# A change to a kernel

A Trainium2 kernel in Tile. Each change is traced through the code before it is run; then its result is given, and at the end why.

## The inputs

From the reference program:

~~~python
D_MODEL = 1024
BATCH = 1
SEQ = 256
DEPTH = 2
N_MIXERS = 2
N_A = (DEPTH + 1) // 2
N_B = DEPTH // 2
CHUNK = 128
A_WIDTH = D_MODEL
A_GROUPS = 8
A_GROUP_DIM = A_WIDTH // A_GROUPS
N_HEADS = 8
HEAD_DIM = D_MODEL // N_HEADS // 2
V_HEAD_DIM = 2 * HEAD_DIM
QK_WIDTH = N_HEADS * 2 * HEAD_DIM
V_WIDTH = N_HEADS * V_HEAD_DIM
Q_BLOCK = 128
ROT_DIM = HEAD_DIM // 4
ROPE_THETA = 500000.0
D_FF = 4 * D_MODEL
PLE_DIM = 256
MAX_POS_OFFSET = 4096
RMS_EPS = 1e-6
LN_EPS = 1e-5
SUBLN_EPS = 1e-5
DEPTH_2 = 1
RET_HEADS = 4
RET_DK = 128
RET_DV = 256
RET_CHUNK = 128
SWA_HEADS = 8
SWA_KV_HEADS = 2
SWA_DH = 64
WINDOW = 128
D_FF_2 = 4 * D_MODEL
EPS = 1e-6
RET_QK = RET_HEADS * RET_DK
RET_V = RET_HEADS * RET_DV
SWA_Q = SWA_HEADS * SWA_DH
SWA_KV = SWA_KV_HEADS * SWA_DH
IN_SPLITS = (RET_QK, RET_QK, RET_V, RET_V, SWA_Q, SWA_KV, SWA_KV, D_MODEL, D_MODEL)
D_IN = sum(IN_SPLITS)
SPLIT_IDX = tuple(int(i) for i in np.cumsum(IN_SPLITS)[:-1])
_drawn_inputs = setup_inputs
def setup_inputs(seed=0):
    out = dict(first_inputs(seed))
    for name, value in second_inputs(seed + 1).items():
        if name != "x":
            out[name + "_2"] = value
    return out
def setup_inputs(seed=0):
    import zlib
    import numpy as np
    out = dict(_drawn_inputs(seed))
    spreads = {}
    factors = {'g_ple_pre': 4.175,
     'a_ln_g': 3.058,
     'a_ln_b': 7.265,
     'ple_b_gate': 8.0,
     'pre_mix_norm_2': 4.161,
     'sinks_2': 14.173,
     'post_mix_norm_2': 21.217,
     'pre_mlp_norm_2': 68.428,
     'post_mlp_norm_2': 99.488}
    for name, (base, spread) in spreads.items():
        noise = np.random.default_rng([zlib.crc32(name.encode()), seed]).standard_normal(out[name].shape)
        drawn = base * np.exp(spread * noise) if base else spread * noise
        out[name] = __import__('jax').numpy.asarray(drawn.astype(out[name].dtype))
    for name, factor in factors.items():
        out[name] = (out[name] * factor).astype(out[name].dtype)
    return out
~~~

## The kernel

This version passes the check below. Parts that the changes do not touch are left out, as marked.

~~~python
from contextlib import ExitStack
import numpy as np
import concourse.bass as bass
import concourse.tile as tile
from concourse import mybir
from concourse._compat import with_exitstack
F32 = mybir.dt.float32
F32R = mybir.dt.float32r
BF16 = mybir.dt.bfloat16
I32 = mybir.dt.int32
AF = mybir.ActivationFunctionType
ALU = mybir.AluOpType
AX = mybir.AxisListType
PSUM = bass.MemoryType.PSUM
P = 128
D = 1024
KT = D // P
DFF = 4 * D
NJ = DFF // 512
LAMBDA_INIT = 0.8 - 0.6 * float(np.exp(-0.3))
TWO_PI = 2.0 * np.pi
C_GAIN = 0
C_SUBLN = 64
C_BS = 65
C_SINK = 73
C_LAM = 81
C_N = 337
K_ID = 0
K_CM = 128
K_FRQ = 256
K_N = 264
V_LNG, V_LNB, V_MIX0, V_FFN0, V_BG0, V_PLE0, V_MIX1, V_FFN1, V_BG1, V_PLE1, V_MIX2, V_FFN2 = range(12)
STREAM = []
N_OLD = 2
def _add(name, gain, n=8, w=1024):
    for u in range(n):
        STREAM.append((name, u, w, gain))
def _ffn(l):
    for j in range(N_OLD):
        STREAM.extend((f"up{l}", 4 * j + i, 512, None) for i in range(4))
    for j in range(N_OLD, NJ):
        STREAM.extend((f"upt{l}", 4 * j + i, 128, None) for i in range(4))
        STREAM.extend((f"down{l}", 4 * (j - N_OLD) + i, 1024, None) for i in range(4))
    for j in range(NJ - N_OLD, NJ):
        STREAM.extend((f"down{l}", 4 * j + i, 1024, None) for i in range(4))
_add("g_v", 0)
# ... lines 47 to 60 left out
_add("kv_s", 6, 2, 256)
_add("v_r", 6)
_add("g_r", 6)
_add("gate_r", 6)
_add("gate_s", 6)
_add("ret_out", None)
_add("swa_out", None, 4)
_add("out2", None)
_ffn(2)
N_UNITS = len(STREAM)
N_RAW, N_HI, N_LO = 5, 12, 12
SPLIT_AHEAD = 11
LEAD = 7
EPI_WAIT = 5
PRIO = 300
LAG, GAP = 2, (2, 3)
PIECE_A, PIECE_D = 1024, 512
POOL_TS = True
RB_WAIT = 4
B_WAIT = 1
N_WARM = 12
HOOK_X, HOOK_REST = 7, 11
L_QK, L_FROM, L_STEP, L_O = 3, 2, 1, 8
N_G4, N_F2, N_VEC = 10, 9, 2
@with_exitstack
def tile_blocks(ctx: ExitStack, tc: tile.TileContext, stream, cols_d, consts_d, vecs_d,
                x_d, xT_d, pT_d, wsT_d, pos_d, dec_d, bias_d, out_d, upto=99):
    nc = tc.nc
    cp = ctx.enter_context(tc.tile_pool(name="cp", bufs=1))
    wp = ctx.enter_context(tc.tile_pool(name="wp", bufs=3))
    gp = ctx.enter_context(tc.tile_pool(name="gp", bufs=N_G4))
    sp = ctx.enter_context(tc.tile_pool(name="sp", bufs=2))
    mp = ctx.enter_context(tc.tile_pool(name="mp", bufs=2))
    pa = ctx.enter_context(tc.tile_pool(name="pa", bufs=4, space=PSUM))
    pm = ctx.enter_context(tc.tile_pool(name="pm", bufs=4, space=PSUM))
    def g4(shape, dt=F32, name="g4"):
        return gp.tile(shape, dt, tag="g4", name=name)
    def f2(shape, dt=F32, name="f2"):
        return sp.tile(shape, dt, tag="f2", name=name, bufs=N_F2)
    def small(shape, name):
        return mp.tile(shape, F32, tag=name, name=name, bufs=3)
    def new_acc(n=2):
        return [pa.tile([P, 512], F32, tag="acc", name="acc") for _ in range(n)]
    def misc(shape=(P, 512), dt=F32):
        return pm.tile(list(shape), dt, tag="misc", name="misc")
    raw_t, hi_t, lo_t = {}, {}, {}
    hooks = {}
    state = {"dma": 0, "split": 0}
    def load_unit(u):
        t = wp.tile([P, 1024], F32, tag="raw", name="raw", bufs=N_RAW)
        nc.sync.dma_start(t, stream[u])
        raw_t[u] = t
    def split_unit(u):
        name, idx, w, gain = STREAM[u]
        raw = raw_t.pop(u)
        hi = wp.tile([P, 1024], F32R, tag="hi", name="hi", bufs=N_HI)
        lo = wp.tile([P, 1024], F32R, tag="lo", name="lo", bufs=N_LO)
        if gain is None:
            w = 1024
        nk = 1024 // w
        pa_, pd = min(w, PIECE_A), min(w, PIECE_D)
        for i in range(nk):
            c = None if gain is None or gain == "subln" else C_GAIN + gain * KT + (idx * nk + i) % KT
            g = sg if gain == "subln" else None if c is None else cols[:, c:c + 1]
            for x in range(i * w, (i + 1) * w, pa_):
                s = slice(x, x + pa_)
                nc.scalar.activation(hi[:, s], raw[:, s], AF.Copy, scale=1.0 if g is None else g)
            for x in range(i * w, (i + 1) * w, pd):
                s = slice(x, x + pd)
# ... lines 130 to 134 left out
        hi_t[u], lo_t[u] = hi, lo
    def pump(u):
        while state["split"] <= min(u + SPLIT_AHEAD, N_UNITS - 1):
            while state["dma"] <= min(state["split"] + N_RAW - 1, N_UNITS - 1):
                if state["dma"] in hooks:
                    hooks.pop(state["dma"])()
                load_unit(state["dma"])
                state["dma"] += 1
            split_unit(state["split"])
            state["split"] += 1
# ... lines 145 to 147 left out
        def __init__(self, gen):
            self.gen, self.due, self.done = gen, 0, False
        def step(self):
            try:
                with tc.high_priority(offset=PRIO):
                    self.due = clock["now"] + (next(self.gen) or 0)
            except StopIteration:
                self.done = True
    def spawn(gen):
        t = Task(gen)
        t.step()
        if not t.done:
            tasks.append(t)
        return t
    def later(gen, ticks):
        t = Task(gen)
        t.due = clock["now"] + ticks
        tasks.append(t)
        return t
    def tick():
        clock["now"] += 1
        for t in list(tasks):
            while not t.done and t.due <= clock["now"]:
                t.step()
            if t.done:
                tasks.remove(t)
    def finish(t):
        while not t.done:
            t.step()
        if t in tasks:
            tasks.remove(t)
    xh0, xl0 = {}, {}
    h = {}
    cols = cp.tile([P, C_N], F32, name="cols")
    consts = cp.tile([P, K_N], F32, name="consts")
# ... lines 183 to 190 left out
    ones = cp.tile([P, P], F32, name="ones")
    nc.vector.memset(ones, 1.0)
    warm = cp.tile([P, 512], BF16, name="warm")
    nc.vector.memset(warm, 0.0)
    for _ in range(N_WARM):
        pw = misc()
        nc.tensor.matmul(pw, warm[:, :P], warm, start=True, stop=True)
    for hf in range(2):
        h[hf] = cp.tile([P, D], F32, name=f"h{hf}")
    mhalf = cp.tile([P, 8], F32, name="mhalf")
    nc.gpsimd.memset(mhalf, -0.5)
    ident = consts[:, K_ID:K_ID + P]
    cmask = consts[:, K_CM:K_CM + P]
    sg = cp.tile([P, 1], F32, name="sg")
    nc.vector.tensor_scalar_mul(sg, cols[:, C_SUBLN:C_SUBLN + 1], 1.0 - LAMBDA_INIT)
    junk = cp.tile([P, 2, 512], BF16, name="junk")
    def vec(i):
        t = sp.tile([P, D], F32, tag="vec", name="vec", bufs=N_VEC)
        nc.sync.dma_start(t, vecs_d[i].partition_broadcast(P))
        return t
    def split_act(src, hi, lo):
        nc.scalar.activation(hi, src, AF.Copy)
        nc.vector.tensor_tensor(out=lo, in0=src, in1=hi.bitcast(F32), op=ALU.subtract)
    def rsqrt_mean(ss, n, eps, name, w=1):
        t = small([P, w], name + "v")
        nc.vector.tensor_scalar(t, ss, 1.0 / n, eps, op0=ALU.mult, op1=ALU.add)
        r = small([P, w], name)
        nc.gpsimd.tensor_tensor(out=r, in0=t, in1=mhalf[:, :w], op=ALU.pow)
        return r
    def sumsq(src, name):
        ss = small([P, 2], name)
        for c in range(2):
            nc.scalar.activation(junk[:, c, :], src[c], AF.Square, scale=1.0 / 32.0, accum_out=ss[:, c:c + 1])
        return ss
    def rsqrt_2(ss, eps, name):
        t = small([P, 1], name + "v")
        (nc.gpsimd if POOL_TS else nc.vector).tensor_scalar(t, ss[:, 0:1], ss[:, 1:2], eps, op0=ALU.add, op1=ALU.add)
        r = small([P, 1], name)
        nc.gpsimd.tensor_tensor(out=r, in0=t, in1=mhalf[:, :1], op=ALU.pow)
        return r
    def halves(t):
        v = t.rearrange("p (c n) -> p c n", c=2) if len(t.shape) == 2 else t
        return [v[:, c, :] for c in range(2)]
    def by_k(t):
        return lambda k: t[:, k, :]
    rs = {}
    xs = {}
    ready = {}
    def in_two(part):
        for _ in part(0):
            pass
        t = later(part(1), B_WAIT)
        def need(k):
            if k >= 4 and not t.done:
                finish(t)
        return need
    def transposed_split(src, hf, n=KT):
        hi = g4([P, n, P], F32R, "xh") if n == KT else f2([P, n, P], F32R, "uh")
        lo = g4([P, n, P], F32R, "xl") if n == KT else f2([P, n, P], F32R, "ul")
        def part(b):
            pt = misc([P, 4, P])
            for i in range(4):
                k = 4 * b + i
                nc.tensor.transpose(pt[:, i, :], src[:, k * P:(k + 1) * P], ident)
            split_act(pt, hi[:, 4 * b:4 * b + 4, :], lo[:, 4 * b:4 * b + 4, :])
            yield 0
        if n == 4:
            for _ in part(0):
                pass
            return by_k(hi), by_k(lo)
        need = in_two(part)
        def get(t):
            def f(k):
                need(k)
                return t[:, k, :]
            return f
        return get(hi), get(lo)
    for hf in range(2):
        hi = g4([P, KT, P], F32R, "xh")
        lo = g4([P, KT, P], F32R, "xl")
# ... lines 271 to 273 left out
        xs[hf] = (by_k(hi), by_k(lo))
    def load_x():
        for hf in range(2):
            nc.sync.dma_start(h[hf], x_d[hf * P:(hf + 1) * P, :])
            rs[hf] = rsqrt_2(sumsq(halves(h[hf]), "ss"), 1e-6, "rstd")
    base = {"u": 0}
    def mm3(acc, xh, xl, wh, wl, start, stop):
        for a, w in zip(acc, wh):
            nc.tensor.matmul(a, xh, w, start=start, stop=False)
        for a, w in zip(acc, wl):
            nc.tensor.matmul(a, xh, w, start=False, stop=False)
        for a, w in zip(acc, wh):
            nc.tensor.matmul(a, xl, w, start=False, stop=stop)
    def product(us, acc, x, k0, first, last, w=1024):
        nk = 1024 // w
        step = min(w, 512)
        nc_ = w // step
        ks = [(u, i, k0 + n * nk + i) for n, u in enumerate(us) for i in range(nk)]
        def part(cs, u, i, k, start, stop):
            ss = [slice(i * w + c * step, i * w + (c + 1) * step) for c in cs]
            mm3([acc[c] for c in cs], x[0](k), x[1](k),
                [hi_t[u][:, s] for s in ss], [lo_t[u][:, s] for s in ss], start, stop)
# ... lines 296 to 305 left out
    def run_units(steps, lead_max=None):
        ends = np.cumsum([n for n, _ in steps])
        u0, n_all = base["u"], int(ends[-1])
        at = [0, 0]
        def step(hf):
            i = at[hf]
            n, f = steps[i]
            b = u0 + int(ends[i]) - n
            for u in range(b, b + n):
                pump(u)
            if i == 0 and hf in ready:
                finish(ready.pop(hf))
            f(list(range(b, b + n)), hf)
            if hf == 1:
                for u in range(b, b + n):
                    del hi_t[u], lo_t[u]
            at[hf] += 1
        def pos(hf):
            return int(ends[at[hf] - 1]) if at[hf] else 0
        while at[1] < len(steps):
            lead = LEAD if lead_max is None else lead_max(pos(1)) if callable(lead_max) else lead_max
            if at[0] < len(steps) and pos(0) < pos(1) + max(lead, 1):
                step(0)
            else:
                step(1)
        base["u"] += n_all
    def group(done, x=None, n=8, w=1024):
        accs = {}
        nk = 1024 // w
        def make(i, m):
            def f(us, hf):
                if i == 0:
                    accs[hf] = new_acc(2 if w == 1024 else 1)
                acc = accs[hf]
                if w == 256:
                    acc = [acc[0][:, :256]]
                product(us, acc, x(hf) if x else xs[hf], i * nk, i == 0, i + m == n, w)
                if i + m == n:
                    with tc.high_priority(offset=PRIO):
                        done(hf, accs.pop(hf))
            return m, f
        return [make(i, 1) for i in range(n - 2)] + [make(n - 2, 2)]
    def to_next(hf, wait):
        def gen():
            rs[hf] = rsqrt_2(sumsq(halves(h[hf]), "ss"), 1e-6, "rstd")
            yield wait
            xs[hf] = transposed_split(h[hf], hf)
        return gen()
    def add_normed(hf, src, gvec, last=False):
        hv, gv = halves(h[hf]), halves(gvec)
        ss = small([P, 2], "ssp")
        ts = []
        for c in range(2):
            nc.scalar.activation(junk[:, c, :], src[c], AF.Square, scale=1.0 / 32.0, accum_out=ss[:, c:c + 1])
            t = f2([P, 512], F32, "t")
            nc.vector.tensor_tensor(out=t, in0=src[c], in1=gv[c], op=ALU.mult)
            ts.append(t)
        r = rsqrt_2(ss, 1e-6, "rstdp")
        for c in range(2):
            nc.vector.scalar_tensor_tensor(out=hv[c], in0=ts[c], scalar=r, in1=hv[c], op0=ALU.mult, op1=ALU.add)
            if last:
                (nc.sync, nc.scalar)[c].dma_start(out_d[hf * P:(hf + 1) * P, c * 512:(c + 1) * 512], hv[c])
    xf = {}
    rb = {}
    def to_ffn(hf, gain, wait):
        def gen():
            rs[hf] = rsqrt_2(sumsq(halves(h[hf]), "ss"), 1e-6, "rstd")
            yield wait
            if hf == 0:
                xf["x"] = [[g4([P, 4, 2, P], F32R, f"xf{n}") for _ in range(2)] for n in "hl"]
            (h0, h1), (l0, l1) = xf["x"]
            his, los = (h0, h1), (l0, l1)
            def part(b):
                pt = misc([P, 4, P])
                for i in range(4):
                    k = 4 * b + i
                    nc.tensor.transpose(pt[:, i, :], h[hf][:, k * P:(k + 1) * P], ident)
                c = C_GAIN + gain * KT + 4 * b
                t = f2([P, 4, P], F32, "xg")
                nc.vector.tensor_tensor(out=t, in0=pt, in1=cols[:, c:c + 4].unsqueeze(2).to_broadcast([P, 4, P]),
                                        op=ALU.mult)
                split_act(t, his[b][:, :, hf, :], los[b][:, :, hf, :])
                yield 0
            need = in_two(part)
            def get(ts):
                def f(k):
                    need(k)
                    return ts[k // 4][:, k % 4, hf, :]
                return f
            xs[hf] = get(his), get(los)
            rbt[hf] = later(rstd_row(hf), RB_WAIT)
        return gen()
    def rstd_row(hf):
        if hf == 0:
            rb["t"] = mp.tile([P, 256], F32, tag="rb", name="rb", bufs=1)
        dg = mp.tile([P, P], F32, tag="dg", name="dg", bufs=1)
        nc.vector.tensor_scalar_mul(dg, ident, rs[hf])
        pb = misc()
        nc.tensor.matmul(pb[:, :P], ones, dg, start=True, stop=True)
        nc.scalar.activation(rb["t"][:, hf * P:(hf + 1) * P], pb[:, :P], AF.Copy)
        yield 0
    def epilogue(gvec, gain=None):
        def done(hf, acc):
            add_normed(hf, acc, gvec())
            if gain is None:
                ready[hf] = spawn(to_next(hf, EPI_WAIT))
            else:
                ready[hf] = spawn(to_ffn(hf, gain, EPI_WAIT))
        return done
    rbt = {}
    def preload(func, src):
        t = small([P, 1], "pre")
        nc.scalar.activation(t, src, func)
    class Vec:
        def __init__(self, i):
            self.i, self.t = i, None
        def __call__(self):
            if self.t is None:
                self.t = vec(self.i)
            return self.t
    def stop_here(level):
        if upto > level:
            return False
        for hf in range(2):
            if hf in ready:
                finish(ready.pop(hf))
            nc.sync.dma_start(out_d[hf * P:(hf + 1) * P, :], h[hf])
        return True
    pTs, pp = {}, {}
    def load_p(l):
        r = f2([P, 2, 256], F32, "pr")
        nc.sync.dma_start(r, pT_d[l])
        hi = f2([P, 2, 256], F32R, "ph")
        lo = f2([P, 2, 256], F32R, "pl")
        split_act(r, hi, lo)
        pTs[l] = (hi, lo)
    def proj(l):
        def f(us, hf):
            s = slice(hf * P, (hf + 1) * P)
            acc = new_acc()
            product(us, acc, (by_k(pTs[l][0][:, :, s]), by_k(pTs[l][1][:, :, s])), 0, True, True)
            t = pp[hf] = g4([P, 2, 512], F32, "pp")
            for c in range(2):
                nc.scalar.activation(t[:, c, :], acc[c], AF.Copy)
        return [(2, f)]
    lng, lnb = Vec(V_LNG), Vec(V_LNB)
    ws = {}
    def load_rest():
        lng(), lnb()
        wsT = ws[0] = g4([P, 8, P], F32, "wsT")
        nc.sync.dma_start(wsT, wsT_d)
        nc.gpsimd.affine_select(out=wsT, in_=wsT, compare_op=ALU.is_ge, fill=0.0, base=0,
                                channel_multiplier=-1, pattern=[[0, 8], [1, P]])
        nc.sync.dma_start(consts, consts_d)
# ... lines 460 to 462 left out
    def v_done(hf, acc):
        def gen():
            v = g4([P, 2, 512], F32, "gv")
            for c in range(2):
                nc.scalar.activation(v[:, c, :], acc[c], AF.Gelu_apprx_tanh, scale=rs[hf])
            st = small([P, 2, 6], "bst")
            for c in range(2):
                nc.vector.bn_stats(st[:, c, :], v[:, c, :])
            mv = small([P, 2], "bmv")
            nc.vector.bn_aggr(mv, st)
            r = rsqrt_mean(mv[:, 1:2], 1, 1e-5, "lnr")
            for c in range(2):
                nc.vector.tensor_scalar(v[:, c, :], v[:, c, :], mv[:, 0:1], r, op0=ALU.subtract, op1=ALU.mult)
            lg = lng().rearrange("p (c n) -> p c n", c=2)
            lb = lnb().rearrange("p (c n) -> p c n", c=2)
            for c in range(2):
                nc.vector.tensor_tensor(out=v[:, c, :], in0=v[:, c, :], in1=lg[:, c, :], op=ALU.mult)
                nc.vector.tensor_tensor(out=v[:, c, :], in0=v[:, c, :], in1=lb[:, c, :], op=ALU.add)
            yield 7
            vf = v.rearrange("p c n -> p (c n)")
            s = g4([P, 8, P], F32, "s")
            for b in range(2):
                ps = misc([P, 4, P])
                for i in range(4):
                    g = 4 * b + i
                    nc.tensor.matmul(ps[:, i, :], ws[0][:, g, :], vf[:, g * P:(g + 1) * P], start=True, stop=True)
                bs = cols[:, C_BS + 4 * b:C_BS + 4 * b + 4].unsqueeze(2).to_broadcast([P, 4, P])
                nc.vector.tensor_tensor(out=s[:, 4 * b:4 * b + 4, :], in0=ps, in1=bs, op=ALU.add)
            s_ps[hf] = s
        s_task[hf] = spawn(gen())
    def u_done(hf, acc):
        def gen():
            u = g4([P, 2, 512], F32, "gu")
            for c in range(2):
                nc.scalar.activation(u[:, c, :], acc[c], AF.Gelu_apprx_tanh, scale=rs[hf])
            finish(s_task[hf])
            s = s_ps.pop(hf).rearrange("p (c g) n -> p c (g n)", c=2)
            for c in range(2):
                nc.vector.tensor_tensor(out=u[:, c, :], in0=u[:, c, :], in1=s[:, c, :], op=ALU.mult)
            yield EPI_WAIT - 1
            yT[hf] = transposed_split(u.rearrange("p c n -> p (c n)"), hf)
        ready[hf] = spawn(gen())
    mix0 = Vec(V_MIX0)
    load_p(0)
    run_units(group(v_done) + group(u_done) + proj(0), lambda n: min(LEAD, 2 + n // 2))
    mix0()
    run_units(group(epilogue(mix0, 1), x=lambda hf: yT[hf]))
    if stop_here(0):
        return
    def ffn(l, done):
        accs, ups, uts = {}, {}, {}
        def up_done(j, hf, ps):
            def gen():
                t = f2([P, 512], F32, "ut")
                nc.scalar.activation(t, ps, AF.Relu, scale=rs[hf])
                nc.vector.tensor_tensor(out=t, in0=t, in1=t, op=ALU.mult)
                yield 4
                uts[hf, j] = transposed_split(t, hf, 4)
            ups[hf, j] = spawn(gen())
        def up_old(j, i):
            def f(us, hf):
                if i == 0:
                    accs["u", hf] = misc()
                ps = accs["u", hf]
                product(us, [ps], xs[hf], 2 * i, i == 0, i == 3, 512)
                if i == 3:
                    up_done(j, hf, ps)
            return 1, f
        def down(j, i, m=1):
            def f(us, hf):
                if (hf, j) in ups:
                    finish(ups[hf, j])
                if j == 0 and i == 0:
                    accs[hf] = new_acc()
                last = j == NJ - 1 and i + m == 4
                product(us, accs[hf], uts[hf, j], i, j == 0 and i == 0, last)
                if last:
                    with tc.high_priority(offset=PRIO):
                        done(hf, accs[hf])
            return m, f
        def up_new(j, i):
            u = base["u"]
            pump(u)
            (h0, h1), (l0, l1) = xf["x"]
            if i == 0:
                ut[j] = [g4([P, 4, 256], F32R, f"ut{n}") for n in "hl"]
                for hf in range(2):
                    uts[hf, j] = tuple((lambda k, t=t, hf=hf: t[:, k, hf * P:(hf + 1) * P]) for t in ut[j])
            if i % 2 == 0:
                accs["n"] = misc([P, 2, 256])
            ps = accs["n"]
            out = ps[:, i % 2, :]
            for k in range(KT):
                s = slice(k * P, (k + 1) * P)
                xh = (h0, h1)[k // 4][:, k % 4].rearrange("p h t -> p (h t)")
                xl = (l0, l1)[k // 4][:, k % 4].rearrange("p h t -> p (h t)")
                nc.tensor.matmul(out, hi_t[u][:, s], xh, start=k == 0, stop=False)
                nc.tensor.matmul(out, hi_t[u][:, s], xl, start=False, stop=False)
                nc.tensor.matmul(out, lo_t[u][:, s], xh, start=False, stop=k == KT - 1)
                if k % 4 == 3:
                    tick()
            del hi_t[u], lo_t[u]
            base["u"] += 1
            if i % 2 == 1:
                t = f2([P, 2, 256], F32, "tt")
                r = rb["t"].unsqueeze(1).to_broadcast([P, 2, 256])
                nc.vector.scalar_tensor_tensor(out=t, in0=ps, scalar=0.0, in1=r, op0=ALU.max, op1=ALU.mult)
                nc.scalar.activation(t, t, AF.Square)
                b = slice(i - 1, i + 1)
                split_act(t, ut[j][0][:, b, :], ut[j][1][:, b, :])
        ut = {}
        run_units([up_old(j, i) for j in range(N_OLD) for i in range(4)])
        for j in range(N_OLD, NJ):
            if j == N_OLD:
                for hf in range(2):
                    finish(rbt[hf])
            for i in range(4):
                up_new(j, i)
            run_units([down(j - N_OLD, i) for i in range(4)], 0)
        tail = [down(j, i) for j in range(NJ - N_OLD, NJ) for i in range(4)]
        run_units(tail[:-2] + [down(NJ - 1, 2, 2)])
    def ple(l, gvec):
        bg = Vec(V_BG0 if l == 0 else V_BG1)
        bg(), gvec()
        def done(hf, acc):
            z = halves(g4([P, 2, 512], F32, "z"))
            b = halves(bg())
            q = halves(pp[hf])
            for c in range(2):
                nc.vector.scalar_tensor_tensor(out=z[c], in0=acc[c], scalar=rs[hf], in1=b[c],
                                               op0=ALU.mult, op1=ALU.add)
                nc.scalar.activation(z[c], z[c], AF.Sigmoid)
                nc.vector.tensor_tensor(out=z[c], in0=z[c], in1=q[c], op=ALU.mult)
            add_normed(hf, z, gvec())
            ready[hf] = spawn(to_next(hf, EPI_WAIT))
            if hf == 1:
                preload(AF.Exp, rs[1])
        preload(AF.Sigmoid, rs[0])
        run_units(group(done))
    pos = mp.tile([P, 2], I32, tag="pos", name="pos", bufs=1)
    nc.sync.dma_start(pos, pos_d)
    ang = mp.tile([P, 2, 8], F32, tag="ang", name="ang", bufs=1)
    posf = mp.tile([P, 2], F32, tag="posf", name="posf", bufs=1)
    nc.vector.tensor_copy(posf, pos)
    for hf in range(2):
        nc.vector.tensor_scalar_mul(ang[:, hf, :], consts[:, K_FRQ:K_FRQ + 8], posf[:, hf:hf + 1])
    kk = mp.tile([P, 2, 8], F32, tag="kk", name="kk", bufs=1)
# ... lines 610 to 616 left out
    for c in (c1, c2, c3):
        nc.vector.scalar_tensor_tensor(out=ang, in0=kk, scalar=-c, in1=ang, op0=ALU.mult, op1=ALU.add)
    lim = 3.1415925
    sin = mp.tile([P, 2, 8], F32, tag="sin", name="sin", bufs=1)
    cos = mp.tile([P, 2, 8], F32, tag="cos", name="cos", bufs=1)
    nc.vector.tensor_scalar(cos, ang, float(np.pi / 2), None, op0=ALU.add)
    wrap = mp.tile([P, 2, 8], F32, tag="kk", name="wrap", bufs=1)
    nc.vector.tensor_scalar(wrap, cos, lim, -TWO_PI, op0=ALU.is_gt, op1=ALU.mult)
    nc.vector.tensor_tensor(out=cos, in0=cos, in1=wrap, op=ALU.add)
    for t, src in ((cos, cos), (sin, ang)):
        nc.vector.tensor_scalar(t, src, lim, -lim, op0=ALU.min, op1=ALU.max)
        nc.scalar.activation(t, t, AF.Sin)
    lam2 = mp.tile([P, 2, 64], F32, tag="lam2", name="lam2", bufs=1)
    lamv = cols[:, C_LAM:C_LAM + 256].rearrange("p (c q d) -> p c q d", c=2, q=2)
    nc.vector.tensor_tensor(out=lam2, in0=lamv[:, :, 0, :], in1=lamv[:, :, 1, :], op=ALU.mult)
    lams = mp.tile([P, 2], F32, tag="lams", name="lams", bufs=1)
    nc.vector.tensor_reduce(out=lams, in_=lam2, axis=AX.X, op=ALU.add)
    nc.scalar.activation(lams, lams, AF.Exp)
    neglam = mp.tile([P, 1], F32, tag="neglam", name="neglam", bufs=1)
    nc.vector.tensor_tensor(out=neglam, in0=lams[:, 1:2], in1=lams[:, 0:1], op=ALU.subtract)
    nc.vector.tensor_scalar_add(neglam, neglam, -LAMBDA_INIT)
    ffn0v = Vec(V_FFN0)
    ffn0v()
    ffn(0, epilogue(ffn0v))
    if stop_here(1):
        return
    ple(0, Vec(V_PLE0))
    if stop_here(2):
        return
    kT = {}
    qT, v_t, tsk, oT = {}, {}, {}, {}
    pend = {}
    def evac_rot(hf, acc):
        t = g4([P, 2, 512], F32, "nat")
        for c in range(2):
            nc.scalar.activation(t[:, c, :], acc[c], AF.Copy, scale=rs[hf])
        r = t.rearrange("p c (g d) -> p (c g) d", d=64)
        xr = r[:, :, 0:16].rearrange("p g (s f) -> p g s f", s=2)
        m = sp.tile([P, 16, 2, 8], F32, tag="rot", name="rot", bufs=2)
        sb = sin[:, hf, :].unsqueeze(1).unsqueeze(1).to_broadcast([P, 16, 2, 8])
        cb = cos[:, hf, :].unsqueeze(1).unsqueeze(1).to_broadcast([P, 16, 2, 8])
        nc.vector.tensor_tensor(out=m, in0=xr, in1=sb, op=ALU.mult)
        nc.vector.tensor_tensor(out=xr, in0=xr, in1=cb, op=ALU.mult)
        nc.vector.tensor_tensor(out=xr[:, :, 0, :], in0=xr[:, :, 0, :], in1=m[:, :, 1, :], op=ALU.subtract)
        nc.vector.tensor_tensor(out=xr[:, :, 1, :], in0=xr[:, :, 1, :], in1=m[:, :, 0, :], op=ALU.add)
        return t.rearrange("p c n -> p (c n)")
    def plain_T(src, dst, n=8, eng=None):
        for b in range((n + 3) // 4):
            w = min(4, n - 4 * b)
            pt = misc([P, 4, P])
            for i in range(w):
                k = 4 * b + i
                nc.tensor.transpose(pt[:, i, :], src[:, k * P:(k + 1) * P], ident)
            nc.scalar.activation(dst[:, 4 * b:4 * b + w, :], pt[:, :w, :], AF.Copy)
    def k_done(hf, acc):
        def gen():
            t = evac_rot(hf, acc)
            if hf == 0:
                load_p(1)
            yield 4
            kT[hf] = g4([P, 8, P], F32, "kT")
            plain_T(t, kT[hf])
        tsk["k", hf] = spawn(gen())
    atT, att_sc = {}, {}
    def q_done(hf, acc):
        nk = P * (hf + 1)
        def gen():
            t = evac_rot(hf, acc)
            yield 4
            qT[hf] = g4([P, 8, P], F32, "qT")
            plain_T(t, qT[hf])
            for x in (0, 1)[:hf + 1]:
                finish(tsk["k", x])
            yield 1
            sums = small([P, 8, 2], "sums")
            atT[hf] = [g4([P, 8, P], F32, "atT") for _ in range(hf + 1)]
            coef = small([P, 8], "coef")
            mx = small([P, 8, 2], "mx")
            tiles = {}
            def scores(h0):
                ps = [misc([P, 2, 256]) for _ in range(2)]
                for hd in (h0, h0 + 1):
                    tiles[hd] = f2([P, 2, 256], F32, "sm")
                    for kb in range(hf + 1):
                        for c in range(2):
                            lo, hi = c * 64, c * 64 + 64
                            nc.tensor.matmul(ps[c][:, hd - h0, kb * P:(kb + 1) * P], qT[hf][lo:hi, hd, :],
                                             kT[kb][lo:hi, hd, :], start=True, stop=True)
                for hd in (h0, h0 + 1):
                    for c in range(2):
                        nc.vector.tensor_tensor_reduce(
                            out=tiles[hd][:, c, :nk], in0=ps[c][:, hd - h0, :nk], in1=cm[hf], scale=0.125,
                            scalar=-3.0e38, op0=ALU.add, op1=ALU.max, accum_out=mx[:, hd, c:c + 1])
            def soft(h0):
                nc.vector.tensor_scalar_mul(mx[:, h0:h0 + 2, :], mx[:, h0:h0 + 2, :], -1.0)
                for hd in (h0, h0 + 1):
                    s = tiles[hd]
                    for c in range(2):
                        nc.scalar.activation(s[:, c, :nk], s[:, c, :nk], AF.Exp, bias=mx[:, hd, c:c + 1],
                                             accum_out=sums[:, hd, c:c + 1])
                rec = small([P, 2], "rec")
                nc.vector.reciprocal(rec, sums[:, h0:h0 + 2, 1])
                nc.vector.scalar_tensor_tensor(out=coef[:, h0:h0 + 2], in0=sums[:, h0:h0 + 2, 0], scalar=neglam,
                                               in1=rec, op0=ALU.mult, op1=ALU.mult)
                for hd in (h0, h0 + 1):
                    s = tiles[hd]
                    nc.vector.scalar_tensor_tensor(out=s[:, 0, :nk], in0=s[:, 1, :nk], scalar=coef[:, hd:hd + 1],
                                                   in1=s[:, 0, :nk], op0=ALU.mult, op1=ALU.add)
            def trans(h0):
                pt = misc([P, 4, P])
                n = 0
                for hd in (h0, h0 + 1):
                    for kb in range(hf + 1):
                        nc.tensor.transpose(pt[:, kb * 2 + hd - h0, :], tiles[hd][:, 0, kb * P:(kb + 1) * P], ident)
                for kb in range(hf + 1):
                    nc.scalar.activation(atT[hf][kb][:, h0:h0 + 2, :], pt[:, kb * 2:kb * 2 + 2, :], AF.Copy)
            for i in range(4 + LAG):
                if i < 4:
                    scores(2 * i)
                    soft(2 * i)
                if i >= LAG:
                    trans(2 * (i - LAG))
                yield GAP[hf]
            att_sc[hf] = sums
        tsk["q", hf] = spawn(gen())
    def v1_done(hf, acc):
        def gen():
            v = g4([P, 2, 512], F32, "v")
            for c in range(2):
                nc.scalar.activation(v[:, c, :], acc[c], AF.Copy, scale=rs[hf])
            v_t[hf] = v.rearrange("p c n -> p (c n)")
            yield 2
            finish(tsk["q", hf])
            yield 1
            po = [misc([P, 4, P]), misc([P, 4, P])]
            for hd in range(8):
                for kb in range(hf + 1):
                    nc.tensor.matmul(po[hd // 4][:, hd % 4, :], atT[hf][kb][:, hd, :],
                                     v_t[kb][:, hd * P:(hd + 1) * P], start=kb == 0, stop=kb == hf)
            r0 = small([P, 8], "r0")
            nc.vector.reciprocal(r0, att_sc[hf][:, :, 0])
            ss = small([P, 8], "oss")
            fac = small([P, 8], "ofac")
            o = g4([P, 8, P], F32, "o")
            for b in range(2):
                s4 = slice(4 * b, 4 * b + 4)
                sq = f2([P, 4, P], F32, "sq")
                nc.scalar.activation(sq, po[b], AF.Square)
                nc.vector.tensor_reduce(out=ss[:, s4], in_=sq, axis=AX.X, op=ALU.add)
                nc.vector.tensor_tensor(out=fac[:, s4], in0=r0[:, s4], in1=r0[:, s4], op=ALU.mult)
                nc.vector.tensor_tensor(out=ss[:, s4], in0=ss[:, s4], in1=fac[:, s4], op=ALU.mult)
                r = rsqrt_mean(ss[:, s4], P, 1e-5, "ors", 4)
                nc.vector.tensor_tensor(out=fac[:, s4], in0=r, in1=r0[:, s4], op=ALU.mult)
                nc.vector.tensor_tensor(out=o[:, s4, :], in0=po[b], in1=fac[:, s4].unsqueeze(2).to_broadcast([P, 4, P]),
                                        op=ALU.mult)
            yield 3
            oT[hf] = transposed_split(o.rearrange("p g n -> p (g n)"), hf)
        ready[hf] = spawn(gen())
    cm2 = mp.tile([P, 256], F32, tag="cm2", name="cm2", bufs=1)
    nc.vector.memset(cm2[:, :P], 0.0)
    nc.vector.tensor_copy(cm2[:, P:], cmask)
    cm = {0: cmask, 1: cm2}
    mix1 = Vec(V_MIX1)
    run_units(group(k_done) + group(q_done) + group(v1_done) + proj(1),
              lambda n: max(L_QK, LEAD - max(0, n - L_FROM) // L_STEP))
    mix1()
    run_units(group(epilogue(mix1, 4), x=lambda hf: oT[hf]), L_O)
    if stop_here(3):
        return
    ffn1v = Vec(V_FFN1)
    ffn1v()
    ffn(1, epilogue(ffn1v))
    ple(1, Vec(V_PLE1))
    if stop_here(4):
        return
    bias = [g4([P, 4, 256], F32, "bias") for _ in range(2)]
    for i in range(2):
        nc.sync.dma_start(bias[i], bias_d[:, 4 * i:4 * i + 4, :])
    dec = g4([P, 2, 4, P], F32, "dec")
    nc.sync.dma_start(dec, dec_d)
    sinks = cols[:, C_SINK:C_SINK + 8]
    qkT, AT, vr, ret, retT, gates, y2 = {}, {}, {}, {}, {}, {}, {}
    ksT = mp.tile([P, 256], F32, tag="ksT", name="ksT", bufs=1)
    qsT, vs, pT2, swaT = {}, {}, {}, {}
    def evac(hf, acc, func=AF.Copy, name="nat", cols_n=1024):
        t = g4([P, 2, 512], F32, name)
        for c in range(cols_n // 512):
            nc.scalar.activation(t[:, c, :], acc[c], func, scale=rs[hf])
        return t
    def qkr_done(hf, acc):
        def gen():
            t = evac(hf, acc).rearrange("p c n -> p (c n)")
            yield 3
            qkT[hf] = g4([P, 8, P], F32, "qkT")
            plain_T(t, qkT[hf])
            yield 2
            for j in range(hf + 1):
                ps = misc([P, 4, P])
                for hd in range(4):
                    nc.tensor.matmul(ps[:, hd, :], qkT[j][:, 4 + hd, :], qkT[hf][:, hd, :], start=True, stop=True)
                a = f2([P, 4, P], F32, "AT")
                nc.vector.tensor_tensor(out=a, in0=ps, in1=dec[:, hf - j], op=ALU.mult)
                AT[j, hf] = a
        tsk["qkr", hf] = spawn(gen())
    def qs_done(hf, acc):
        def gen():
            t = evac(hf, acc, cols_n=512)
            yield 3
            qsT[hf] = f2([P, 4, P], F32, "qsT")
            plain_T(t[:, 0, :], qsT[hf], 4)
        tsk["qs", hf] = spawn(gen())
    def kvs_done(hf, acc):
        def gen():
            t = mp.tile([P, 256], F32, tag="kvs", name="kvs", bufs=2)
            nc.scalar.activation(t, acc[0][:, :256], AF.Copy, scale=rs[hf])
            vs[hf] = t[:, P:]
            yield 3
            plain_T(t[:, :P], ksT[:, hf * P:(hf + 1) * P].unsqueeze(1), 1)
            finish(tsk["qs", hf])
            yield 1
            nk = P * (hf + 1)
            off = 256 - nk
# ... lines 839 to 865 left out
            def trans(r0):
                for g in range(2):
                    pt = misc([P, 4, P])
                    for i in range(2):
                        for kb in range(hf + 1):
                            nc.tensor.transpose(pt[:, kb * 2 + i, :], tiles[g, r0][:, i, kb * P:(kb + 1) * P], ident)
                    hd = 4 * g + r0
                    for kb in range(hf + 1):
                        nc.scalar.activation(pts[kb][:, hd:hd + 2, :], pt[:, kb * 2:kb * 2 + 2, :], AF.Copy)
# ... lines 875 to 898 left out
    def vr_done(hf, acc):
        def gen():
            v = evac(hf, acc, name="vr")
            vr[hf] = v.rearrange("p c n -> p (c n)")
            yield 2
            finish(tsk["qkr", hf])
            yield 0
            r_t = g4([P, 4, 256], F32, "ret")
            st = small([P, 4, 6], "rst")
            mv = small([P, 4, 2], "rmv")
            po = [misc([P, 2, 256]), misc([P, 2, 256])]
            for hd in range(4):
                for j in range(hf + 1):
                    nc.tensor.matmul(po[hd // 2][:, hd % 2, :], AT[j, hf][:, hd, :], vr[j][:, hd * 256:(hd + 1) * 256],
                                     start=j == 0, stop=j == hf)
            for hd in range(4):
                nc.vector.bn_stats(st[:, hd, :], po[hd // 2][:, hd % 2, :])
                nc.vector.bn_aggr(mv[:, hd, :], st[:, hd, :])
            r = rsqrt_mean(mv[:, :, 1], 1, 1e-6, "rrs", 4)
            for hd in range(4):
                nc.vector.tensor_scalar(r_t[:, hd, :], po[hd // 2][:, hd % 2, :], mv[:, hd, 0:1], r[:, hd:hd + 1],
                                        op0=ALU.subtract, op1=ALU.mult)
            ret[hf] = r_t.rearrange("p h e -> p (h e)").rearrange("p (c n) -> p c n", c=2)
        tsk["ret", hf] = spawn(gen())
    def gr_done(hf, acc):
        def gen():
            g = evac(hf, acc, AF.Silu, "gr")
            finish(tsk["ret", hf])
            r = ret[hf]
            for c in range(2):
                nc.vector.tensor_tensor(out=r[:, c, :], in0=r[:, c, :], in1=g[:, c, :], op=ALU.mult)
            yield 5
            retT[hf] = transposed_split(r.rearrange("p c n -> p (c n)"), hf)
        tsk["gr", hf] = spawn(gen())
    def gate_done(i):
        def done(hf, acc):
            gates[i, hf] = evac(hf, acc, AF.Sigmoid, "gate")
        return done
    def yr_done(hf, acc):
        m = gates[0, hf]
        for c in range(2):
            nc.vector.tensor_tensor(out=m[:, c, :], in0=acc[c], in1=m[:, c, :], op=ALU.mult)
    def ys_done(hf, acc):
        def gen():
            m, gs = gates[0, hf], gates[1, hf]
            for c in range(2):
                nc.vector.tensor_tensor(out=gs[:, c, :], in0=acc[c], in1=gs[:, c, :], op=ALU.mult)
                nc.vector.tensor_tensor(out=m[:, c, :], in0=m[:, c, :], in1=gs[:, c, :], op=ALU.add)
            yield EPI_WAIT - 1
            y2[hf] = transposed_split(m.rearrange("p c n -> p (c n)"), hf)
        ready[hf] = spawn(gen())
    def xret(hf):
        if not tsk["gr", hf].done:
            finish(tsk["gr", hf])
        return retT[hf]
    def xswa(hf):
        if not tsk["swa", hf].done:
            finish(tsk["swa", hf])
        return swaT[hf]
    mix2 = Vec(V_MIX2)
    run_units(group(qkr_done) + group(qs_done, n=4, w=512) + group(kvs_done, n=2, w=256)
              + group(vr_done) + group(gr_done) + group(gate_done(0)) + group(gate_done(1))
              + group(yr_done, x=xret) + group(ys_done, x=xswa, n=4))
    mix2()
    run_units(group(epilogue(mix2, 7), x=lambda hf: y2[hf]))
    if stop_here(5):
        return
    ffn2v = Vec(V_FFN2)
    ffn2v()
    ffn(2, lambda hf, acc: add_normed(hf, acc, ffn2v(), last=True))
def _cols(v):
    return v.reshape(KT, P).T
def _unit(w, u, width):
    nk = 1024 // width
    if width == 128:
        blk = w[:, u * P:(u + 1) * P]
    elif width == 512 and w.shape[1] > 512:
        j, i = divmod(u, 4)
        blk = w[i * nk * P:(i + 1) * nk * P, j * 512:(j + 1) * 512]
    else:
        blk = w[u * nk * P:(u + 1) * nk * P]
    return blk.reshape(nk, P, width).transpose(1, 0, 2).reshape(P, 1024)
def _constants():
    f = np.float32
    i = np.arange(P)
    c = np.zeros((P, K_N), f)
    c[:, K_ID:K_ID + P] = np.eye(P, dtype=f)
    c[:, K_CM:K_CM + P] = np.where(i[:, None] >= i[None, :], f(0), f(-1e30))
# ... lines 987 to 1000 left out
CONSTS, DEC, BIAS = _constants()
# ... lines 1002 to 1024 left out
    for i, (name, u, width, _) in enumerate(STREAM):
# ... lines 1026 to 1052 left out
def build(nc, arrays, upto=99):
    aps = {n: nc.dram_tensor(f"in_{n}", a.shape, mybir.dt.from_np(a.dtype), kind="ExternalInput").ap()
           for n, a in arrays.items()}
    out = nc.dram_tensor("out_0", (256, D), F32, kind="ExternalOutput").ap()
    with tile.TileContext(nc) as tc:
        with tc.manual_schedule(engines={mybir.EngineType.PE, mybir.EngineType.SP}):
            tile_blocks(tc, aps["stream"], aps["cols"], aps["consts"], aps["vecs"], aps["x"], aps["xT"],
                        aps["pT"], aps["wsT"], aps["pos"], aps["dec"], aps["bias"], out, upto=upto)
def kernel(**inputs):
    import concourse.bacc as bacc
    from concourse.bass_utils import run_bass_kernel_spmd
    nc = bacc.Bacc("TRN2", target_bir_lowering=False, num_devices=1)
    arrays = _layout(inputs)
    build(nc, arrays)
    r = run_bass_kernel_spmd(nc, [{f"in_{n}": a for n, a in arrays.items()}], core_ids=[0])
    return r.results[0]["out_0"].reshape(1, 256, D)
~~~

## The check

Each version is built for the chip and then run in the instruction-level simulator with its race detector on. The run must end, and the outputs must be finite and agree with the reference within bounds. A version can fail by a data race, a semaphore race, a deadlock, NaN or inf, wrong values, a read of memory that it has not written, or a refusal by the build. The simulator fills memory that was never written with NaN and refuses most reads of bytes that still belong to an earlier tile. Tile gives a tile its slot at its first write; tiles of one tag take their slots in the order in which the code first writes them, while other ready work may be reordered; a deadlock over slots is found when the kernel is built.

## Change 1, to the kernel above

~~~diff
--- before.py
+++ after.py
@@ -76,7 +76,7 @@
 LAG, GAP = 2, (2, 3)
 PIECE_A, PIECE_D = 1024, 512
 POOL_TS = True
-RB_WAIT = 4
+UT_WAIT = 4
 B_WAIT = 1
 N_WARM = 12
 HOOK_X, HOOK_REST = 7, 11
@@ -351,22 +351,26 @@
             yield wait
             xs[hf] = transposed_split(h[hf], hf)
         return gen()
-    def add_normed(hf, src, gvec, last=False):
+    def add_normed(hf, src, gvec, last=False, by=None):
         hv, gv = halves(h[hf]), halves(gvec)
         ss = small([P, 2], "ssp")
         ts = []
         for c in range(2):
-            nc.scalar.activation(junk[:, c, :], src[c], AF.Square, scale=1.0 / 32.0, accum_out=ss[:, c:c + 1])
+            nc.scalar.activation(junk[:, c, :], src[c], AF.Square, scale=by[:, 1:] if by is not None else 1.0 / 32.0,
+                                 accum_out=ss[:, c:c + 1])
             t = f2([P, 512], F32, "t")
-            nc.vector.tensor_tensor(out=t, in0=src[c], in1=gv[c], op=ALU.mult)
+            if by is None:
+                nc.vector.tensor_tensor(out=t, in0=src[c], in1=gv[c], op=ALU.mult)
+            else:
+                nc.vector.scalar_tensor_tensor(out=t, in0=src[c], scalar=by[:, :1], in1=gv[c], op0=ALU.mult, op1=ALU.mult)
             ts.append(t)
         r = rsqrt_2(ss, 1e-6, "rstdp")
         for c in range(2):
             nc.vector.scalar_tensor_tensor(out=hv[c], in0=ts[c], scalar=r, in1=hv[c], op0=ALU.mult, op1=ALU.add)
             if last:
                 (nc.sync, nc.scalar)[c].dma_start(out_d[hf * P:(hf + 1) * P, c * 512:(c + 1) * 512], hv[c])
+    r2 = {}
     xf = {}
-    rb = {}
     def to_ffn(hf, gain, wait):
         def gen():
             rs[hf] = rsqrt_2(sumsq(halves(h[hf]), "ss"), 1e-6, "rstd")
@@ -387,32 +391,24 @@
                 split_act(t, his[b][:, :, hf, :], los[b][:, :, hf, :])
                 yield 0
             need = in_two(part)
+            r2[hf] = small([P, 2], "r2")
+            nc.vector.tensor_tensor(out=r2[hf][:, :1], in0=rs[hf], in1=rs[hf], op=ALU.mult)
+            nc.vector.tensor_scalar_mul(r2[hf][:, 1:], r2[hf][:, :1], 1.0 / 32.0)
             def get(ts):
                 def f(k):
                     need(k)
                     return ts[k // 4][:, k % 4, hf, :]
                 return f
             xs[hf] = get(his), get(los)
-            rbt[hf] = later(rstd_row(hf), RB_WAIT)
         return gen()
-    def rstd_row(hf):
-        if hf == 0:
-            rb["t"] = mp.tile([P, 256], F32, tag="rb", name="rb", bufs=1)
-        dg = mp.tile([P, P], F32, tag="dg", name="dg", bufs=1)
-        nc.vector.tensor_scalar_mul(dg, ident, rs[hf])
-        pb = misc()
-        nc.tensor.matmul(pb[:, :P], ones, dg, start=True, stop=True)
-        nc.scalar.activation(rb["t"][:, hf * P:(hf + 1) * P], pb[:, :P], AF.Copy)
-        yield 0
-    def epilogue(gvec, gain=None):
+    def epilogue(gvec, gain=None, by=None):
         def done(hf, acc):
-            add_normed(hf, acc, gvec())
+            add_normed(hf, acc, gvec(), by=None if by is None else by[hf])
             if gain is None:
                 ready[hf] = spawn(to_next(hf, EPI_WAIT))
             else:
                 ready[hf] = spawn(to_ffn(hf, gain, EPI_WAIT))
         return done
-    rbt = {}
     def preload(func, src):
         t = small([P, 1], "pre")
         nc.scalar.activation(t, src, func)
@@ -511,12 +507,13 @@
         return
     def ffn(l, done):
         accs, ups, uts = {}, {}, {}
+        def relu2(t, ps):
+            nc.vector.scalar_tensor_tensor(out=t, in0=ps, scalar=0.0, in1=ps, op0=ALU.max, op1=ALU.mult)
         def up_done(j, hf, ps):
             def gen():
                 t = f2([P, 512], F32, "ut")
-                nc.scalar.activation(t, ps, AF.Relu, scale=rs[hf])
-                nc.vector.tensor_tensor(out=t, in0=t, in1=t, op=ALU.mult)
-                yield 4
+                relu2(t, ps)
+                yield UT_WAIT
                 uts[hf, j] = transposed_split(t, hf, 4)
             ups[hf, j] = spawn(gen())
         def up_old(j, i):
@@ -565,17 +562,12 @@
             base["u"] += 1
             if i % 2 == 1:
                 t = f2([P, 2, 256], F32, "tt")
-                r = rb["t"].unsqueeze(1).to_broadcast([P, 2, 256])
-                nc.vector.scalar_tensor_tensor(out=t, in0=ps, scalar=0.0, in1=r, op0=ALU.max, op1=ALU.mult)
-                nc.scalar.activation(t, t, AF.Square)
+                relu2(t, ps)
                 b = slice(i - 1, i + 1)
                 split_act(t, ut[j][0][:, b, :], ut[j][1][:, b, :])
         ut = {}
         run_units([up_old(j, i) for j in range(N_OLD) for i in range(4)])
         for j in range(N_OLD, NJ):
-            if j == N_OLD:
-                for hf in range(2):
-                    finish(rbt[hf])
             for i in range(4):
                 up_new(j, i)
             run_units([down(j - N_OLD, i) for i in range(4)], 0)
@@ -637,7 +629,7 @@
     nc.vector.tensor_scalar_add(neglam, neglam, -LAMBDA_INIT)
     ffn0v = Vec(V_FFN0)
     ffn0v()
-    ffn(0, epilogue(ffn0v))
+    ffn(0, epilogue(ffn0v, by=r2))
     if stop_here(1):
         return
     ple(0, Vec(V_PLE0))
@@ -785,7 +777,7 @@
         return
     ffn1v = Vec(V_FFN1)
     ffn1v()
-    ffn(1, epilogue(ffn1v))
+    ffn(1, epilogue(ffn1v, by=r2))
     ple(1, Vec(V_PLE1))
     if stop_here(4):
         return
@@ -965,7 +957,7 @@
         return
     ffn2v = Vec(V_FFN2)
     ffn2v()
-    ffn(2, lambda hf, acc: add_normed(hf, acc, ffn2v(), last=True))
+    ffn(2, lambda hf, acc: add_normed(hf, acc, ffn2v(), last=True, by=r2[hf]))
 def _cols(v):
     return v.reshape(KT, P).T
 def _unit(w, u, width):
~~~

### Trace

1. The hunks in order.
- `RB_WAIT` gives way to `UT_WAIT = 4`, the same number that `up_done` yielded before.
- `add_normed` gains `by`: the Square takes `scale=by[:, 1:]`, and `t` comes from a `scalar_tensor_tensor` with `in0=src[c]`, `scalar=by[:, :1]`, `in1=gv[c]`. `r2 = {}` is added and `rb` is removed.
- `to_ffn` writes `r2[hf]`, a [P, 2] fp32 tile of tag "r2" (bufs 3) in `mp`. `rstd_row`, tags "rb" and "dg", one `misc()` per half and `rbt` are removed. `epilogue` passes `by[hf]`.
- `ffn` gains `relu2(t, ps)`, and `up_done` uses it in place of Relu plus the square. It touches tag "f2" and PSUM tag "misc".
- `up_new` uses `relu2(t, ps)` in place of the `rb` multiply and the Square, and `finish(rbt[hf])` goes.
- The three `ffn` calls pass `r2`.

2. The arithmetic. Does moving the norm factor keep the result? Before, u = (relu(ps)·rs)² per token. After, u' = max(ps, 0)·ps = relu(ps)², so u = rs²·u'. The down product is linear per token, so acc_old = rs²·acc_new, and tokens lie on the partitions of `acc`. In `add_normed` the Square computes (acc·rs²/32)², summed over 2 × 512 columns, which is the mean of acc_old² over 1024. `t = (src·by[:, :1])·gv` equals acc_old·gv. With `r2[:, :1] = rs·rs` and `r2[:, 1:] = r2[:, :1]/32`, both terms match the old ones, eps included. The intent is algebraically exact.

3. Magnitudes. Without rs, ps grows with |h|. In layer 2 `post_mix_norm_2` is scaled by 21 and `pre_mlp_norm_2` by 68, so ps may reach the order of 1e3 to 1e4 and its square 1e8. That is far inside the fp32 range, and the hi/lo split is relative, so no inf arises. `junk` receives the scaled values as before.

4. Who writes `r2[hf]` before it is read? `to_ffn` runs as `ready[hf]`. `run_units` executes `finish(ready.pop(hf))` at `i == 0` of the first `up_old` step, so the generator reaches the `r2` lines before any up product. `by[hf]` is looked up inside `done`, at the end of the last `down`, so it finds the current tile. Both columns are written: `r2[hf][:, :1]` first, then `r2[hf][:, 1:]` from it, two VectorE instructions on one tile whose dependency Tile tracks. In `done`, `add_normed` comes before `spawn(to_next(...))`, and `r2` is not rewritten there. The read is covered.

5. Slots of tag "r2", bufs 3. Allocations: layer 0 takes hf 0 and hf 1, layer 1 the third and fourth, layer 2 the fifth and sixth. The fourth needs the slot of the first, whose last readers are the Squares and `scalar_tensor_tensor` of the layer 0 FFN epilogue, traced long before. The fifth and sixth need the second and third, read last in the layer 0 and layer 1 epilogues. At most two are live at once, so no cycle forms.

6. Lifetime of `rs[hf]` (tag "rstd", bufs 3). Its readers in the FFN were Relu and `rstd_row`; now it is only the `r2` product right after it is made. The lifetime shortens, which frees slots earlier.

7. Removed blocks and their waits. `finish(rbt[hf])` forced the `rstd_row` tasks to be traced before `up_new`. It did not force `part(1)` of `in_two`. That part is forced by `need(k)` for `k >= 4` in `up_old` with i = 2 (k0 = 4) for both halves, and `run_units` ends both halves before `up_new` reads `xf["x"]`. The body of `product` that walks `ks` is left out. Removing one `misc()` per half only lowers the pressure on the four "misc" slots. SBUF shrinks by "rb" (1 KiB) and "dg" (512 B) and grows by three small tiles.

8. Legality of the new `add_normed` operands. For the FFN, `src[c]` is a PSUM tile from `new_acc()`. The new `scalar_tensor_tensor` has `in0` in PSUM, `in1=gv[c]` in SBUF and a [P, 1] fp32 pointer scalar in SBUF: one tensor input from PSUM. The Square takes a [P, 1] pointer as scale together with `accum_out`; the Trainium skill, page "ScalarE activation tables: per-element evaluation and per-set limits", states that scale may be a per-partition SBUF pointer, with PSUM operands and the accumulator output. ScalarE and VectorE both read `src[c]`, one bank, and Tile serialises same-bank pairs of two engines within a tensor. These operands are legal.

9. Legality of `relu2`. The line is `nc.vector.scalar_tensor_tensor(out=t, in0=ps, scalar=0.0, in1=ps, op0=ALU.max, op1=ALU.mult)`. Where does `ps` lie? In `up_old`, `accs["u", hf] = misc()` and `ps = accs["u", hf]` is passed to `up_done`. In `up_new`, `accs["n"] = misc([P, 2, 256])`. `misc` allocates from `pm`, a pool with `space=PSUM`. So `in0` and `in1` are both tensor inputs from PSUM. The old line in `up_new` had `in1=r` from `rb["t"]` in SBUF, and the old `up_done` squared the SBUF tile `t`. The Trainium skill, page "PSUM — Partial Sum Buffer", states that a VectorE instruction may take at most one tensor input from PSUM, and that given two the chip reads the second as zeros without an error. The exceptions it lists are pointer scalars and the match-value pairs, and `in1=ps` is neither. The instruction breaks the rule.

10. Following it through. The first call is layer 0, j = 0, hf = 0, after `i == 3` of `up_old`, on a [128, 512] fp32 bank. It repeats for j = 0, 1 in both halves, then for j = 2 to 7 at i = 1 and 3, in all three layers. On the chip each call would give max(ps, 0)·0 = 0, so every `ut` tile and every FFN output would be zero, the epilogue would add 0·rsqrt(1e-6) = 0, and the output would be finite and wrong. The Trainium skill does not say which stage of the build tests this rule. The operand memories are static and visible when the instruction is emitted.

11. Weighing. The arithmetic, the `r2` writes, the slot counts and the removed waits all close. The one fault is `relu2`, which is present on every schedule: two PSUM tensor inputs on VectorE, an operand form the hardware rules do not allow. The check builds for the chip before it simulates, so a refusal of this instruction should be met first, at the `relu2(t, ps)` of `up_done` in layer 0. Should the build admit it, wrong values with zeroed FFN outputs rank second. The forecast is a refusal by the build.

Verdict before the run: the build refuses it (chance of passing: 4 in 100).

### Result

The version was refused by the build.

~~~text
AssertionError: scalar_tensor_tensor: in0 and in1 cannot both be in PSUM; an instruction reads at most one non-scalar input from PSUM (copy one to SBUF first)
  line 158, in spawn: t.step()
  line 153, in step: self.due = clock["now"] + (next(self.gen) or 0)
  line 515, in gen: relu2(t, ps)
  line 511, in relu2: nc.vector.scalar_tensor_tensor(out=t, in0=ps, scalar=0.0, in1=ps, op0=ALU.max, op1=ALU.mult)
~~~

## Trying a fix

Step 9 found this fault: the message's `in0` and `in1` are both `ps`, a PSUM tile from `misc`, in `relu2` at line 511, first called by `up_done` at line 515. If the product stays on VectorE, one factor must reach it from SBUF; mending `relu2` cures both callers.

~~~diff
--- before.py
+++ after.py
@@ -509,5 +509,6 @@
         accs, ups, uts = {}, {}, {}
         def relu2(t, ps):
-            nc.vector.scalar_tensor_tensor(out=t, in0=ps, scalar=0.0, in1=ps, op0=ALU.max, op1=ALU.mult)
+            nc.scalar.activation(t, ps, AF.Relu)
+            nc.vector.tensor_tensor(out=t, in0=t, in1=t, op=ALU.mult)
         def up_done(j, hf, ps):
             def gen():
~~~

Relu puts max(ps, 0) into the SBUF tile `t`, and the product then reads only `t`, so no instruction has two PSUM tensor inputs. The square stays without `rs`, as `r2` expects. No tile or slot is added. The remaining risk is a second fault in the `by` operands or in the order left by the removed `rstd_row`, which the refusal hid; both look sound in the printed code. Chance of passing: 91 in 100.

The patched version passed the check.

The pass confirms that the patch cures the fault for the check: `relu2` reads PSUM once, through ScalarE, and squares the SBUF tile `t`. The `r2` path now ran too, though no hunk was tested alone, and the patched version was not run on a chip. It gives up the single fused instruction; copying `ps` to SBUF and passing the copy as `in1` would be another way to mend it.

## Why change 1 failed

A VectorE instruction may take at most one non-scalar input from PSUM. The rule comes from the message; the Trainium skill, page "PSUM — Partial Sum Buffer", states the same limit. The kernel before the change kept it: `up_done` read `ps` with a ScalarE Relu and squared the SBUF tile `t`, and `up_new` took `in1=r` from `rb["t"]` in SBUF.

On a chip. The build refuses this version, so no program exists and nothing reaches a chip.

The trace in hindsight. Step 9 decided it. Step 10 left open which stage tests the rule; the message settles that the build does, at the call that step 11 expected. Step 6 is loose where it puts the `r2` product right after `rs[hf]` is made: `yield wait` and the first part of the transposes lie between, which does no harm. Step 7 rested partly on the left-out body of `product`, and the magnitudes in step 3 were a guess. The patched version keeps the `r2` lines, leaves the waits removed and passed, which fits steps 2, 4, 5 and 7 without testing any of them alone.

To carry over. When a change fuses steps into one VectorE instruction with two tensor inputs, follow each input to its pool at every call site; one tile named as both `in0` and `in1` counts twice. At most one tensor input may come from PSUM; pointer scalars and the inputs of the match-value pairs do not count.
